# A change to a kernel

A Trainium2 kernel in raw Bass. Each change is traced through the code before it is run; then its result is given, and at the end why.

## The inputs

From the reference program:

~~~python
D_MODEL = 1024
BATCH = 1
SEQ = 512
DEPTH = 2
GRID_W = 64
CTX_LEN = 256
QBLK = 128
ROPE_THETA = 10000.0
EPS = 1e-6
POOL_GROUPS = 4
POOL_CH = 64
POOL_DIM = POOL_GROUPS * POOL_CH
POOL_WINDOWS = (2, 4, 8, 16)
HEAD_DIM = 64
GQA_HEADS = 12
GQA_KV_HEADS = 4
GQA_GROUP = GQA_HEADS // GQA_KV_HEADS
GQA_Q_DIM = GQA_HEADS * HEAD_DIM
GQA_KV_DIM = GQA_KV_HEADS * HEAD_DIM
L0_IN = POOL_DIM + GQA_Q_DIM + 2 * GQA_KV_DIM
L0_MIX = POOL_DIM + GQA_Q_DIM
MLA_HEADS = 8
MLA_NOPE = 64
MLA_ROPE = 32
MLA_QK = MLA_NOPE + MLA_ROPE
MLA_V = 64
MLA_Q_LORA = 384
MLA_KV_LORA = 256
NA_HEADS = 8
NA_HEAD_DIM = 64
NA_DIM = NA_HEADS * NA_HEAD_DIM
NA_ROWS = 8
NA_COLS = 16
L1_IN = MLA_Q_LORA + MLA_KV_LORA + MLA_ROPE + 3 * NA_DIM
L1_MIX = MLA_HEADS * MLA_V + NA_DIM
FFN_DIM = -(-8 * D_MODEL // (3 * 256)) * 256
DEPTH_2 = 1
N_HEADS = D_MODEL // HEAD_DIM
N_MOBA = N_HEADS // 4
N_FOX = (N_HEADS - N_MOBA) // 2
N_DIL = N_HEADS - N_MOBA - N_FOX
N_ALIBI = N_MOBA + N_DIL
def setup_inputs(seed=0):
    out = dict(first_inputs(seed))
    for name, value in second_inputs(seed + 1).items():
        if name != "x":
            out[name + "_2"] = value
    return out
def setup_inputs(seed=0):
    import zlib
    import numpy as np
    out = dict(_drawn_inputs(seed))
    spreads = {}
    factors = {'l0_norm_mix': 3.039,
     'l0_pool_scale': 3.076,
     'l0_q_gain': 8.0,
     'l0_k_gain': 8.0,
     'l1_norm_mix': 6.691,
     'l1_mla_q_a_gain': 8.0,
     'l1_mla_kv_a_gain': 4.081,
     'l1_mla_q_gain': 8.0,
     'l1_mla_k_gain': 8.0,
     'l1_na_q_gain': 8.0,
     'l1_na_k_gain': 8.0,
     'l1_na_rpb': 8.0,
     'attn_norm_2': 2.983,
     'q_gain_2': 6.324,
     'k_gain_2': 6.273,
     'out_gain_2': 37.494,
     'mlp_norm_2': 10.606}
    for name, (base, spread) in spreads.items():
        noise = np.random.default_rng([zlib.crc32(name.encode()), seed]).standard_normal(out[name].shape)
        drawn = base * np.exp(spread * noise) if base else spread * noise
        out[name] = jnp.asarray(drawn.astype(out[name].dtype))
    for name, factor in factors.items():
        out[name] = (out[name] * factor).astype(out[name].dtype)
    return out
~~~

## The kernel

This version passes the check below. Parts that the changes do not touch are left out, as marked.

~~~python
from contextlib import ExitStack
import numpy as np
import concourse.bass as bass
from concourse import mybir
ALU = mybir.AluOpType
ACT = mybir.ActivationFunctionType
F32 = mybir.dt.float32
F32R = mybir.dt.float32r
AX_X = mybir.AxisListType.X
P = 128
D = 1024
KD = D // P
TX, TC = 512, 256
T = TX + TC
# ... lines 15 to 29 left out
RING = 4
X_ONLY = ((0, TX),)
X_CTX = ((0, TX), (TX, TC))
def shape_tables():
# ... lines 34 to 56 left out
    rope = np.stack([np.cos(a0), np.sin(a0)], 1).astype(np.float32)
# ... lines 58 to 61 left out
    icnt = np.zeros((P, 2, T), np.float32)
    for g, w in enumerate(POOL_W):
        for lo_t, n in ((0, TX), (TX, TC)):
            t = np.arange(n)
            cnt = np.clip(t - w // 2 + w, 0, n) - np.clip(t - w // 2, 0, n)
            icnt[64 * (g % 2):64 * (g % 2) + 64, g // 2, lo_t:lo_t + n] = 1.0 / cnt
# ... lines 68 to 84 left out
    return {"mats": mats, "rope": rope, "tokrope": tokrope, "icnt": icnt, "namask": namask, "band": band, "sel": sel}
# ... lines 86 to 90 left out
def build(nc, A, out):
    with ExitStack() as ctx:
# ... lines 93 to 102 left out
        raw = sb("raw", [P, RING, KD, P])
# ... lines 104 to 107 left out
        ssq = sb("ssq", [P, T])
        rt = sb("rt", [P, 2, TX])
        vreg = sb("vreg", [P, 2 * T])
        rope = sb("rope", [P, 2, TX])
# ... lines 112 to 128 left out
        pad_dram = nc.dram_tensor("rpb_padded", (NAH * 15, 47), F32, kind="Internal").ap()
        hhi = big_a[:, 0:KD * T].rearrange("p (k t) -> p k t", k=KD)
        hlo = big_a[:, KD * T:].rearrange("p (k t) -> p k t", k=KD)
        ahi = big_b[:, 0:KD * T].rearrange("p (k t) -> p k t", k=KD)
        alo = big_b[:, KD * T:].rearrange("p (k t) -> p k t", k=KD)
        af, bf = plain_a[:], plain_b[:]
        def part(base, at, *dims):
            n = int(np.prod(dims))
            v = base[:, at:at + n]
            if len(dims) == 1:
                return v
            return v.rearrange("p (a b) -> p a b", a=dims[0])
        ident, ones_d, blk64, ones_q, ones_kv, rot64 = (mats[:, i, :] for i in range(6))
        halves = vrow[:, 0, :]
# ... lines 143 to 151 stand in the diff
        ckvn, cqn = part(bf, 8192, 2, T), part(bf, 9728, 3, TX)
        mqT, mkT = part(af, 0, MH, TX), part(af, MH * TX, MH, T)
        o1 = part(af, 10240, 4, TX)
        mvx, mvc = part(bf, 10240, 4, 512), part(vreg, 0, 2, 512)
        tab_a, tab_b = part(af, 4096, 4, 768), part(af, 0, 4, 512)
        namask, rpb_rows = ssq[:], arow[:].rearrange("p a b -> p (a b)").rearrange("p (a b) -> p a b", a=4)
        ot12, nrm2 = rope, vreg[:, 1024:1024 + TX]
        craw = part(vreg, 0, 3, TX)
        krbuf = ssq
        invb, invt = ssq[:, 0:TX], stat[:, 2, 0:16]
        krr, krsq = part(ssq, 0, 6, MROPE), part(ssq, 192, 6, MROPE)
        krt = [part(ssq, 384 + 128 * i, 4, MROPE) for i in range(2)]
        krb, krs = ssq[:, 640:646], ssq[:, 648:654]
        tcos, tsin = (part(rope[:, 0, :], 128 * i, 4, MROPE) for i in range(2))
        rgain = [rope[:, 0, 256 + MROPE * i:256 + MROPE * i + MROPE] for i in range(2)]
        cosg = [part(rope[:, 1, :], 256 * i, 4, MROPE) for i in range(2)]
        sing = [part(rope[:, 1, :], 256 * i + 128, 4, MROPE) for i in range(2)]
        wkv1 = rt[:].rearrange("p a b -> p (a b)")
        kvraw = part(bf, 5120, 2, T)
        q2T, k2T, v2 = part(bf, 0, 8, TX), part(bf, 4096, 8, TX), part(bf, 8192, 4, D)
        ot3 = part(af, 0, 2, TX)
        foxtab = af[:, 1024:1024 + 7680].rearrange("p (a b c) -> p a b c", a=3, b=2)
        slopetab = [rt, part(af, 8704, 2, TX)]
        band0, sel = part(af, 9728, TX), part(af, 10240, N_FOX, P)
        diag3, ssg3 = part(af, 11008, TX), part(af, 11520, TX)
# ... lines 177 to 179 left out
        rsm12 = rt[0:8, 0, :].rearrange("p (a b) -> p a b", a=4)
        rsm3 = rope[0:8, 1, :].rearrange("p (a b) -> p a b", a=4)
        sqg = [ssq[:, 0:TX], arow[:, 0, :]]
        nrm3 = part(bf, 4096, KD, TX)
        fhi = big_b[:, 0:4096].rearrange("p (k t) -> p k t", k=KD)
        flo = big_b[:, 4096:8192].rearrange("p (k t) -> p k t", k=KD)
        gsig = part(vreg, 0, 3, TX)
        cum = rope[:, 0, :]
        lsig = rope[:, 1, :]
        xtok = part(af, 0, 6, D)
        ostage = part(af, 0, 4, D)
        zpad, zrow = part(bf, 0, 47), part(bf, 128, 31)
# ... lines 192 to 217 left out
        landed = [sem(f"landed{i}") for i in range(RING)]
        raw_free = [sem(f"raw_free{i}") for i in range(RING)]
# ... lines 220 to 222 left out
        gfree = [sem(f"gfree{i}") for i in range(4)]
        plan = {}
        cnt = {"r": 0, "u": 0, "g": 0, "a": 0}
        ring_dmas = []
        ring_total = []
        unit_ring = []
        def use_ring(n_dmas=1):
            r = cnt["r"]
            cnt["r"] += 1
            before = ring_total[r - RING] if r >= RING else 0
            ring_total.append(before + 16 * n_dmas)
            return r
        def plan_unit(key, split=True, n_dmas=1, r=None):
# ... lines 236 to 238 left out
            if split:
                u = cnt["u"]
                cnt["u"] += 1
                unit_ring.append(r)
            plan[key] = (u, r, cnt["g"])
            cnt["g"] += 1
        def plan_aux(key, group=None):
            if group is None:
                group = cnt["g"]
                cnt["g"] += 1
            plan[key] = (cnt["a"], group)
            cnt["a"] += 1
            return group
        def plan_ada(l, i):
            for q in range(4):
                plan_unit(("ada", l, i, q), split=False)
                if q:
                    cnt["g"] -= 1
                    plan["ada", l, i, q] = plan["ada", l, i, q][:2] + (cnt["g"] - 1,)
# ... lines 258 to 268 left out
        def plan_inputs(st, units, vts, sums, two=(), ada=(), deferred=None):
# ... lines 270 to 272 left out
            for n in range(len(units) + 2):
                if n < len(units):
                    plan_unit((st, "U", n), True, 2 if n in two else 1, early)
                    early = None
                    seq.append(("U", n))
# ... lines 278 to 292 left out
                if n - 2 in sums and sums[n - 2]["rope"]:
                    plan_aux((st, "R", n - 2))
                    seq.append(("R", n - 2))
            plan[st, "seq"] = seq
        def item(s, dst, gain, n, mat, rope=False, raw_at=None, start=True, stop=True, members=None, parts=None):
            return dict(parts=parts, s=s, dst=dst, gain=gain, n=n, mat=mat, rope=rope, raw=raw_at,
                        start=start, stop=stop, members=members)
        VC = {}
        at = 0
        for name, n in (("c", 8), ("c_ctx", 8), ("an2", 8), ("mn2", 8), ("pscale", 2), ("qa", 3), ("kva", 2),
                        ("og2", 8), ("q2", 8), ("k2", 8), ("q0", 1), ("k0", 1), ("nq", 1), ("nk", 1),
                        ("mq", 1), ("mk", 1)):
            VC[name] = at
            at += n
        VROWS2 = at
# ... lines 308 to 316 stand in the diff
            a = 6 * (t // 3) + t % 3
            L0_COLS[n] = [(256 + HD * a, HD), (256 + HD * (a + 3), HD)]
            S0[n] = item(2 + t, q0T[:, t], vc("q0"), T, blk64, rope=True)
        ADA_IN0 = [(0, 4 + i) for i in range(8)]
# ... lines 321 to 326 stand in the diff
            early = None
            n_dmas = 5 if key == ("wout", 0) else 1
            for m in range(KD):
                plan_unit(key + (m,), n_dmas=n_dmas, r=early)
                early = None
                if 0 < m <= len(ada) and ada[m - 1]:
                    plan_aux(("adaT",) + ada[m - 1])
                if m < len(ada) and ada[m]:
                    early = use_ring(n_dmas)
                    plan_ada(*ada[m])
        def plan_wout(l):
            plan_square(("wout", l), ADA_WOUT0 if l == 0 else ())
        def plan_ffn(l, chunks, gated):
            for c, (f0, nf) in enumerate(chunks):
# ... lines 341 to 383 left out
        OT_TILES0 = part(bf, PB, 2, T)
# ... lines 385 to 451 left out
        class Pairs:
            def __init__(self, st, units, per, lag, banks, wide, spread):
# ... lines 454 to 458 left out
                self.use = {}
# ... lines 460 to 478 left out
            def take(self, key):
                self.use[key] = len(self.use)
            def bank(self, key):
                b = self.use[key] % 2
# ... lines 483 to 497 left out
        PA0 = Pairs("att0", pair_units(), 6, 1, 1, T, X_CTX)
        for n in range(PA0.n + 3):
            t = PA0.last_of(n - 2)
            if t is not None:
                PA0.take(("sums", t))
            t = PA0.last_of(n - 3)
            if t is not None:
                for i in range(2):
                    PA0.take(("spread", t, i))
            if 2 <= n < PA0.n + 2:
                PA0.take(("pv", n - 2))
# ... lines 509 to 542 left out
        PH = {}
# ... lines 544 to 546 left out
        stage_sems("set", "cond", "tables", "zero", "rows", "cols", "xload", "padrow", "pad", "poolw", "poolz",
                   "silu", "b", "icnt", "band", "steps", "mats", "cszero", "adasel", "halves", "tri")
        stage_sems("in0", "pooling", "pooled", "pooly", "pooldone")
# ... lines 550 to 565 left out
        def input_counts(sums, vts):
            n = len(sums)
            stops = sum(1 for it in sums.values() if it["stop"])
            ropes = sum(1 for it in sums.values() if it["rope"])
            return (len(vts), len(vts), n, stops, stops, ropes)
        shared_sems(("in_vcopy", "in_vdone", "in_square", "in_std", "in_normed", "in_rotated"),
                    [("in0", input_counts(S0, L0_V)), ("in1", input_counts(S1, range(4))),
                     ("in2", input_counts(S2, range(8)))])
        shared_sems(("pair_scores", "pair_max", "pair_prob", "pair_turned", "pair_pta", "pair_ptd", "pair_pv", "pair_ofree",
                     "pair_rs", "pair_rst", "pair_rsm", "pair_rb", "pair_nrm", "pair_hi", "pair_lo"),
                    [(C.st, (C.n, 2 * C.n, 2 * C.n, len(C.by), C.n_act, C.n_dve, C.n, len(C.use), C.tiles, C.tiles, C.tiles)
                      + (C.tiles * len(C.spread),) * 2 + n_split) for C, n_split in ((PA0, (12, 12)), (PA1, (0, 0)), (PA2, (4, 4)), (PA3, (8, 8)))])
# ... lines 578 to 583 left out
        def when(what, count):
            return PH[what], count + BASE.get(what, 0)
        def product_of(key, j=0):
            u, r, _ = plan[key]
            if u is None:
                return raw_free[r % RING], r // RING + 1
# ... lines 590 to 592 left out
        def group_of(key):
            return plan[key][-1]
        def release(ins, key):
            return ins.then_inc(gfree[group_of(key) % 4], 1)
        def free(eng, key):
            eng.sem_inc(gfree[group_of(key) % 4], 1)
        def ps(key, n=T, rows=P):
            return G[group_of(key) % 4][0:rows, 0:n]
        block = ctx.enter_context(nc.Block())
        @block.sync
        def _(sp):
            def load_ada(l, i, q):
                w = A[f"l{l}_ada_w"].rearrange("(k p) n -> p k n", p=P)
                r = plan["ada", l, i, q][1]
                if r >= RING:
                    sp.wait_ge(raw_free[r % RING], r // RING)
                sp.dma_start(raw[:, r % RING].rearrange("p (a b) c -> p a (b c)", a=2),
                             w[:, 2 * q:2 * q + 2, 512 * i:512 * i + 512]).then_inc(landed[r % RING], 16)
            with nc.allow_non_contiguous_dma(reason="small vectors"):
# ... lines 612 to 618 left out
                for q in range(RING):
# ... lines 620 to 623 left out
            def load(r, blocks, j=0, rows=KD):
                if r >= RING:
                    sp.wait_ge(raw_free[r % RING], r // RING + j)
                at = 0
                for src, width in blocks:
                    ins = sp.dma_start(raw[:, r % RING, 0:rows, at:at + width], src)
                    ins.then_inc(landed[r % RING], 16)
# ... lines 631 to 636 left out
            def inputs(st, name, cols, ada_groups=()):
                w = columns(name) if len(A[name].shape) == 2 else A[name].rearrange("a (k p) n -> p (a k) n", p=P)
                for n in range(len(cols)):
                    if n == 0 or n > len(ada_groups):
                        load(plan[st, "U", n][1], [(w[:, :, c:c + m], m) for c, m in cols[n]])
                    if n < len(ada_groups):
                        load(plan[st, "U", n + 1][1], [(w[:, :, c:c + m], m) for c, m in cols[n + 1]])
# ... lines 644 to 656 left out
            def paired_rows(m):
# ... lines 658 to 660 left out
                if r >= RING:
                    sp.wait_ge(raw_free[r % RING], r // RING)
                sp.dma_start(raw[:, r % RING, 0:2, :], columns("l0_w_out")[:, 0:2, cols]).then_inc(landed[r % RING], 16)
                for h in range(2):
                    for g in range(2):
                        sp.dma_start(raw[HD * h:HD * h + HD, r % RING, 2 + 3 * g:5 + 3 * g, :],
                                     heads[h][:, g, :, cols]).then_inc(landed[r % RING], 16)
# ... lines 668 to 695 left out
            inputs("in0", "l0_w_in", L0_COLS, ADA_IN0)
# ... lines 697 to 699 left out
            sp.wait_ge(*when(("in0", "rotated"), 8))
            sp.dma_start(wkv1, wkv[:, 1, :]).then_inc(PH["lat", "wkv"], 16)
            inputs("in1", "l1_w_in", L1_COLS)
            for i, (w, width) in enumerate(((wq[:, 0], 768), (wq[:, 1], 768), (wq[:, 2], 768), (wkv[:, 0], 1024))):
                r = LATW[i]
                sp.wait_ge(raw_free[r % RING], r // RING)
                sp.dma_start(raw[:, r % RING].rearrange("p a b -> p (a b)")[:, 0:width],
                             w).then_inc(landed[r % RING], 16)
# ... lines 708 to 724 left out
        def _(pool):
# ... lines 726 to 733 left out
            pool.tensor_copy(zpad[0:NAH * 15, 8:39], zrow[0:NAH * 15, ::-1]).then_inc(PH["set", "pad"], 1)
# ... lines 735 to 737 left out
            def lower(u, j=0):
                r = unit_ring[u]
                pool.wait_ge(hi_done, u + 1 + 4 * j)
                pool.tensor_tensor(wlo[:, u % 2], raw[:, r % RING], whi[:, u % 2].bitcast(F32),
                                   ALU.subtract).then_inc(raw_free[r % RING], 1)
# ... lines 743 to 751 left out
            def rope_gains():
                pool.wait_ge(*when(("lat", "cos"), 16))
                pool.wait_ge(*when(("lat", "gain"), 32))
                for g, c, s in zip(rgain, cosg, sing):
                    pool.tensor_tensor(c, tcos, g.rearrange("p (o c) -> p o c", o=1).broadcast_to([P, 4, MROPE]), ALU.mult)
                    gh = g.rearrange("p (o b h c) -> p o b h c", o=1, b=2, h=2)
                    for half in range(2):
                        ins = pool.tensor_tensor(rope_half(s, half), rope_half(tsin, half),
                                                 gh[:, :, :, 1 - half, :].broadcast_to([P, 4, 2, 8]), ALU.mult)
                ins.then_inc(PH["lat", "table"], 1)
            def local_tables():
                for t in range(4):
                    for h in range(2):
# ... lines 765 to 777 left out
                        for v, table in enumerate((tab_a[:, slot, 0:TC], tab_a[:, slot, 2 * TC:3 * TC],
                                                   tab_b[:, slot, TC:2 * TC])):
                            mask = namask[:, TC * v:TC * v + TC].rearrange("p (b r c) -> p b r c", b=4, r=8)
                            ins = pool.tensor_tensor(table.rearrange("p (b r c) -> p b r c", b=4, r=8), rel, mask, ALU.add)
# ... lines 782 to 798 left out
            def fox_tables(head):
# ... lines 800 to 802 left out
                for qt in range(4):
# ... lines 804 to 806 left out
                    ins = pool.tensor_tensor(table[:, P * qt:P * qt + P], row[:, P * qt:P * qt + P], tri, ALU.add)
# ... lines 808 to 812 left out
            def causal_tables():
                pool.wait_ge(unit_done, plan["in2", "U", 27][0] + 1)
# ... lines 815 to 819 left out
                    fox_tables(head)
                add_squares(0)
                for head in range(4, 6):
                    fox_tables(head)
                pool.wait_ge(*when(("att3", "max"), 2 * 4 * 3))
                slope_tables(6)
                slope_tables(7)
                add_squares(1)
            first = {k: plan[k][0] for k in (("up", 0, 0, 0), ("down", 0, 2, 0), ("wout", 0, 0), ("wout", 1, 0),
                                             ("in2", "U", 0), ("wout", 2, 0))}
            first["in1"] = plan["in1", "U", 0][0]
            pool_steps = [0]
            def pooled(ins):
                pool_steps[0] += 1
# ... lines 834 to 840 stand in the diff
                pooled(pool.tensor_tensor(pb[:, 2:L - 1], pa[:, 1:L - 2], pa[:, 3:L], ALU.add))
            def wider_sums():
                pooled(pool.tensor_tensor(pa[:, 4:L - 3], pb[:, 2:L - 5], pb[:, 6:L - 1], ALU.add))
                pooled(pool.tensor_tensor(pb[:, 8:L - 7], pa[:, 4:L - 11], pa[:, 12:L - 3], ALU.add))
            def window_means(i, half):
                rows = slice(HD * half, HD * half + HD)
                sums = pb if half else pa
                for t0, w, p0 in ((0, TX, 8), (TX, TC, 24 + TX)):
                    d = dT[rows, i, t0:t0 + w]
                    pooled(pool.tensor_tensor(d, sums[rows, p0:p0 + w], d, ALU.mult))
# ... lines 851 to 874 stand in the diff
            for u in range(first["down", 0, 2, 0], first["in1"] + 6):
                lower(u)
            rope_gains()
            for u in range(first["in1"] + 6, first["wout", 1, 0]):
                lower(u)
            local_tables()
            lower(first["wout", 1, 0])
            lower(first["wout", 1, 0] + 1)
            lower(first["wout", 1, 0] + 2)
            lower(first["wout", 1, 0] + 3)
            lowers(first["wout", 1, 0] + 4, first["in2", "U", 0])
            for u in range(first["in2", "U", 0], first["in2", "U", 0] + 8):
                lower(u)
            pool.wait_ge(*when(("set", "band"), 16))
            pool.wait_ge(*when(("att2", "nrm"), 4))
            slope_tables(0)
            for u in range(first["in2", "U", 0] + 8, first["wout", 2, 0] + 2):
# ... lines 892 to 895 left out
            lowers(first["wout", 2, 0] + 4, cnt["u"])
        @block.scalar
        def _(act):
            n_split = cnt["u"]
            def upper(u, j=0):
                r = unit_ring[u]
                act.wait_ge(landed[r % RING], ring_total[r] + 16 * j)
                if u >= 2:
                    act.wait_ge(unit_done, u - 1 + 4 * j)
                act.activation(whi[:, u % 2], raw[:, r % RING], ACT.Copy).then_inc(hi_done, 1)
# ... lines 906 to 912 left out
            def ada(l, i):
# ... lines 914 to 918 left out
                release(act.activation(arow[:, turn % 2, :], G[group_of(key) % 4][:, 0:512], ACT.Copy), key)
            def residual_square(i, m, n):
                act.wait_ge(*when((f"res{i}", "x"), m + 1))
                if m >= 2:
                    act.wait_ge(*when((f"res{i}", "ssq"), m - 1))
# ... lines 924 to 931 left out
            def norm(i, ranges, shift):
# ... lines 933 to 936 left out
                act.wait_ge(gfree[group_of(("norm", i)) % 4], group_of(("norm", i)) // 4 + 1)
                act.sem_inc(PH[f"norm{i}", "std"], 1)
# ... lines 939 to 944 left out
            def inputs(st, sums, vts, n_units, other, prefetch=True, ada_groups=(), deferred=None):
                vs = sorted(vts)
                done_std = 0
                for n in range(n_units + 1):
                    if n == 1 and deferred is not None:
                        deferred_root(deferred)
                    if n < n_units:
                        key = (st, "U", n)
# ... lines 953 to 1033 left out
            def pair_attention():
                C = PA0
                for n in range(C.n + 4):
                    turned_copy(C, n - 1, 0)
                    exponentials(C, n)
                    turned_copy(C, n - 1, 2)
                    t = C.last_of(n - 3)
                    if t is not None:
                        for i, (t0, wi) in enumerate(X_CTX):
                            act.wait_ge(*when(("att0", "nrm"), 2 * t + i + 1))
                            act.activation(hhi[:, 2 + t, t0:t0 + wi], nrm0[:, t0:t0 + wi],
                                           ACT.Copy).then_inc(PH["att0", "hi"], 1)
            def latent_rows():
# ... lines 1047 to 1050 left out
                for n in range(LAT + 2):
                    key = ("lat", "rows", n)
                    latent = n < LAT_Q
                    if n < LAT:
                        act.wait_ge(*auxiliary(key))
                        for r in LATW[0:3] if n == LAT_Q - 1 else LATW[3:] if n == LAT - 1 else ():
                            act.sem_inc(raw_free[r % RING], 1)
# ... lines 1058 to 1224 left out
            with nc.allow_non_contiguous_dma(reason="small vectors"):
# ... lines 1226 to 1228 left out
                act.dma_start(rope[:], A["rope"][:, 0:2]).then_inc(PH["set", "tables"], 16)
# ... lines 1230 to 1249 left out
                act.dma_start(dT, A["icnt"]).then_inc(PH["set", "icnt"], 16)
# ... lines 1251 to 1258 left out
                    act.wait_ge(*auxiliary("vec"))
                    act.dma_start(halves[0:12], A["mats"][0:12, 6]).then_inc(PH["set", "halves"], 16)
                for m in XIN_AFTER[i]:
                    residual_square(0, m, T)
            root_table()
            upper(0)
            upper(1)
            norm(0, X_CTX, lambda k, q: mod[:, 0, k, q:q + 1])
            def pool_tile(i):
                def f(key):
                    g = ps(key)
                    act.activation(upad[:, i, 8:8 + TX], g[:, 0:TX], ACT.Copy)
                    ins = act.activation(upad[:, i, 24 + TX:24 + T], g[:, TX:T], ACT.Copy)
# ... lines 1272 to 1282 stand in the diff
            norm(2, X_CTX, lambda k, q: mod[:, 1, k, q:q + 1])
            act.dma_start(rope[:, 0, 0:256], A["tokrope"]).then_inc(PH["lat", "cos"], 16)
            for i, name in enumerate(("l1_mla_q_gain", "l1_mla_k_gain")):
                act.dma_start(rgain[i], bass.AP(A[name].tensor, HD, [[0, P], [1, MROPE]])).then_inc(PH["lat", "gain"], 16)
            def kr_rows(key):
                g = ps(key)
                ins = act.activation(krbuf[HD:MQK, :], g[HD:MQK, :], ACT.Copy)
                ins.then_inc(PH["in1", "kr"], 1)
                act.wait_ge(*when(("in1", "kr"), 1))
                free(act, key)
            inputs("in1", S1, (14, 15, 16, 17), 18, {5: kr_rows}, prefetch=False)
            latent_rows()
            act.wait_ge(*when(("lat", "tok"), LAT))
            act.dma_start(namask, A["namask"].rearrange("p a b -> p (a b)")).then_inc(PH["att2", "mask"], 16)
# ... lines 1297 to 1320 left out
            act.wait_ge(unit_done, plan["in2", "U", 27][0] + 1)
# ... lines 1322 to 1328 left out
        def _(pe):
            def take_group(g):
                if g >= 4:
                    pe.wait_ge(gfree[g % 4], g // 4)
            def unit(key, rhi, rlo, ranges, k_tiles=KD, j=0, h_ready=None, between={}):
                u, r, g = plan[key]
                pe.wait_ge(raw_free[r % RING], r // RING + 1 + j)
                if g >= 4:
                    pe.wait_ge(gfree[g % 4], g // 4 + j)
# ... lines 1338 to 1349 left out
            def first_units(keys, ranges_of, h_ready, rhs=(hhi, hlo), order=range(KD), after=0):
                for key in keys:
                    _, r, g = plan[key]
                    pe.wait_ge(raw_free[r % RING], r // RING + 1)
# ... lines 1354 to 1367 left out
            def ada(l, i):
                g = plan["ada", l, i, 0][2]
                take_group(g)
                for q in range(4):
                    r = plan["ada", l, i, q][1]
                    pe.wait_ge(landed[r % RING], ring_total[r])
                    w = raw[:, r % RING].rearrange("p (a b) c -> p a (b c)", a=2)
# ... lines 1375 to 1378 left out
                    mm.then_inc(raw_free[r % RING], 1)
            def ada_turn(l, i):
# ... lines 1381 to 1383 left out
                pe.wait_ge(gfree[group_of(key) % 4], group_of(key) // 4 + 1)
# ... lines 1385 to 1390 left out
            def latent_rows():
                for r in LATW:
                    pe.wait_ge(landed[r % RING], ring_total[r])
                pe.wait_ge(*when(("lat", "wkv"), 16))
                flat = [raw[:, r % RING].rearrange("p a b -> p (a b)") for r in LATW]
# ... lines 1396 to 1426 left out
            def norm(i, n):
                a, g = plan["norm", i]
                pe.wait_ge(*when((f"res{i}", "ssq"), KD))
                take_group(g)
                for t in range(n // P):
                    mm = pe.matmul(G[g % 4][:, t:t + 1], ssq[:, P * t:P * t + P], ones_d[:, 0:1], start=True, stop=True)
# ... lines 1433 to 1440 left out
            def mean_squares(i):
                a, g = plan["norm", i]
                pe.wait_ge(*when((f"res{i}", "ssq"), KD))
                take_group(g)
                for t in range(4):
                    mm = pe.matmul(G[g % 4][:, t:t + 1], ssq[:, P * t:P * t + P], ones_d[:, 0:1], start=True, stop=True)
# ... lines 1447 to 1453 left out
            def inputs(st, sums, vts, rhs, n_units, ranges_of, h_ready=None, deferred=None):
                vs = sorted(vts)
                for op, n in plan[st, "seq"]:
# ... lines 1457 to 1462 left out
                    if op == "U":
                        if deferred is not None and n < 2:
                            unit((st, "U", n), rhs[0], rhs[1], ranges_of(n), h_ready=h_ready if n == 0 else None,
                                 between=late_norm(deferred) if n else {})
                        elif n == 0:
                            first_units([(st, "U", 0), (st, "U", 1)], ranges_of, h_ready)
                        elif n > 1:
                            unit((st, "U", n), rhs[0], rhs[1], ranges_of(n))
# ... lines 1471 to 1494 left out
            def all_groups(g_done):
                for q in range(4):
                    uses = (g_done - q + 3) // 4
                    if uses > 0:
                        pe.wait_ge(gfree[q], uses)
            def pair_bank(C, key):
                if C.use[key] >= 2:
                    pe.wait_ge(*when((C.st, "ofree"), C.use[key] - 1))
# ... lines 1503 to 1557 left out
            def pair_attention():
                C = PA0
                pe.wait_ge(*when(("set", "halves"), 16))
                for n in range(C.n + 4):
                    pair_scores(C, n)
                    pair_sums(C, C.last_of(n - 2))
                    pair_spread(C, C.last_of(n - 3), rsm0)
                    pair_turn(C, n - 1, 0)
                    pair_turn(C, n - 1, 1)
                    pair_values(C, n - 2)
                    pair_turn(C, n - 1, 2)
# ... lines 1569 to 1655 left out
                else:
                    pe.wait_ge(*when(("set", "tables"), 16))
                    pe.wait_ge(*when(("set", "rows"), 16 * 24))
                    a, g = plan["vec"]
                    pe.transpose(G[g % 4][:, 0:P], vrow[:, 0, :], ident)
                    aux(pe.transpose(G[g % 4][:, P:P + VROWS2], vrow[0:VROWS2, 1, :], ident[0:VROWS2, 0:VROWS2]))
                    pe.wait_ge(*when(("set", "xload"), 32))
                for m in XIN_AFTER[i]:
                    a, g = plan["xin", m]
                    take_group(g)
                    for t in range(6):
                        mm = pe.transpose(G[g % 4][:, P * t:P * t + P], xtok[:, t, P * m:P * m + P], ident)
                    aux(mm)
            pe.wait_ge(*when(("set", "mats"), 16))
# ... lines 1670 to 1687 stand in the diff
            wout(0, (hhi, hlo), X_CTX)
            norm(1, T)
            ffn(0, FFN_CHUNKS, X_CTX, ("norm1", "h"))
            norm(2, T)
            inputs("in1", S1, (14, 15, 16, 17), (hhi, hlo), 18,
                   lambda n: X_ONLY if n < 3 or 6 <= n < 10 else X_CTX, h_ready=("norm2", "h"))
            pe.wait_ge(*when(("in1", "normed"), 2))
            latent_key_rows()
            latent_rows()
            pe.wait_ge(*when(("lat", "vcopy"), 6))
            all_groups(group_of(("lat", "turn", LAT - 1)) + 1)
            plain_attention(PA1, rsm12)
            pe.wait_ge(*when(("in1", "vdone"), 4))
            pe.wait_ge(*when(("in1", "normed"), 10))
            pe.wait_ge(*when(("att1", "ofree"), len(PA1.use)))
            plain_attention(PA2, rsm12)
            pe.wait_ge(*when(("att2", "ofree"), len(PA2.use)))
# ... lines 1705 to 1712 left out
            pe.wait_ge(*when(("in2", "vdone"), 8))
            pe.wait_ge(*when(("in2", "cum"), 1))
            all_groups(group_of(("in2", "U", 27)) + 1)
            causal_attention()
            pe.wait_ge(*when(("att3", "ofree"), len(PA3.use)))
# ... lines 1718 to 1729 left out
        def _(dve):
# ... lines 1731 to 1744 left out
            def modulation_gain(l, s):
                key = ("adaT", l, (24 * s + 15) // 4)
                dve.wait_ge(gfree[group_of(key) % 4], group_of(key) // 4 + 1)
# ... lines 1748 to 1751 left out
            def sum_squares(i, m, n):
                dve.wait_ge(*when((f"res{i}", "sq"), m + 1))
                if m == 0:
                    ins = dve.tensor_copy(ssq[:, 0:n], sq[:, 0, 0:n])
                else:
                    dve.wait_ge(*when((f"res{i}", "ssq"), m))
                    ins = dve.tensor_tensor(ssq[:, 0:n], ssq[:, 0:n], sq[:, m % 2, 0:n], ALU.add)
                ins.then_inc(PH[f"res{i}", "ssq"], 1)
            def norm(i, ranges, gain, shift):
# ... lines 1761 to 1772 left out
                for k in range(KD + 1):
                    if k < KD:
                        if k >= 2:
                            dve.wait_ge(*when((f"norm{i}", "h"), k - 1))
                        for q, (t0, w) in enumerate(ranges):
                            ins = dve.scalar_tensor_tensor(out=tmp[:, k % 2, t0:t0 + w], in0=xT[:, k, t0:t0 + w],
# ... lines 1779 to 1784 left out
                    if k >= 1:
                        dve.wait_ge(*when((f"norm{i}", "hi"), k))
                        for q, (t0, w) in enumerate(ranges):
                            ins = dve.scalar_tensor_tensor(out=hlo[:, k - 1, t0:t0 + w], in0=tmp[:, (k - 1) % 2, t0:t0 + w],
# ... lines 1789 to 1802 left out
            def inputs(st, sums, vts, n_units, vdst, extra=None, ada_groups=(), evacuate={}):
                vs = sorted(vts)
                done = rotated = 0
                for n in range(1, n_units + 2):
# ... lines 1807 to 1814 left out
                    if n - 1 in sums and sums[n - 1]["stop"]:
# ... lines 1816 to 1820 left out
                        dve.wait_ge(gfree[group_of(key) % 4], group_of(key) // 4 + 1)
                        members = it["members"] or [(qr[:, it["s"] % 2, 0:w], it["dst"][:, 0:w], it["gain"])]
                        for src, dst, gain in members:
                            ins = dve.scalar_tensor_tensor(out=dst, in0=src, scalar=gain, in1=rs,
# ... lines 1825 to 1827 left out
                    if n - 2 in sums and sums[n - 2]["rope"]:
                        it, key = sums[n - 2], (st, "R", n - 2)
                        dve.wait_ge(*auxiliary(key))
                        if rotated:
                            dve.wait_ge(*when((st, "rotated"), rotated))
                        rotated += 1
                        release(dve.tensor_tensor(rt[:, 0, :], ps(key, TX), rope[:, 1, :], ALU.mult), key)
                        link(dve.tensor_tensor(rt[:, 1, :], it["dst"][:, 0:TX], rope[:, 0, :], ALU.mult))
                        dve.wait_ge(gfree[group_of(key) % 4], group_of(key) // 4 + 1)
                        dve.tensor_tensor(it["dst"][:, 0:TX], rt[:, 1, :], rt[:, 0, :],
                                          ALU.add).then_inc(PH[st, "rotated"], 1)
# ... lines 1839 to 1863 left out
            def pair_masked(C, t, rsm):
# ... lines 1865 to 1872 left out
                dve.sem_inc(PH[C.st, "ofree"], 1)
            def pair_copies(C, n):
# ... lines 1875 to 1883 left out
                if 0 <= m < C.n:
                    dve.wait_ge(*when((C.st, "pv"), m + 1))
                    dve.tensor_copy(C.units[m]["out"], C.bank(("pv", m))[:, 0:P]).then_inc(PH[C.st, "ofree"], 1)
            def pair_attention():
                C = PA0
                for n in range(C.n + 5):
                    pair_evacuate(C, n)
                    pair_reciprocals(C, C.last_of(n - 1))
                    pair_masked(C, C.last_of(n - 2), rsm0)
                    t = C.last_of(n - 3)
                    if t is not None:
                        for i, (t0, wi) in enumerate(X_CTX):
                            dve.wait_ge(*when(("att0", "rb"), 2 * t + i + 1))
                            dve.tensor_tensor(nrm0[:, t0:t0 + wi], OT_TILES0[:, t % 2, t0:t0 + wi],
                                              C.bank(("spread", t, i))[:, 0:wi], ALU.mult).then_inc(PH["att0", "nrm"], 1)
                            dve.wait_ge(*when(("att0", "nrm"), 2 * t + i + 1))
                            dve.sem_inc(PH["att0", "ofree"], 1)
                    t = C.last_of(n - 4)
                    if t is not None:
                        for i, (t0, wi) in enumerate(X_CTX):
                            dve.wait_ge(*when(("att0", "hi"), 2 * t + i + 1))
                            dve.tensor_tensor(hlo[:, 2 + t, t0:t0 + wi], nrm0[:, t0:t0 + wi],
                                              hhi[:, 2 + t, t0:t0 + wi].bitcast(F32),
                                              ALU.subtract).then_inc(PH["att0", "lo"], 1)
                    pair_copies(C, n - 1)
# ... lines 1909 to 1913 left out
            def rotated_rows(t, x, cos, sin):
                dve.tensor_tensor(t[0], x, cos, ALU.mult)
                for half in range(2):
                    ins = dve.tensor_tensor(rope_half(t[1], half), rope_half(x, 1 - half), rope_half(sin, half), ALU.mult)
# ... lines 1918 to 1929 left out
            def latent_rows():
                latent_key_rows()
                for n in range(LAT):
# ... lines 1933 to 1936 left out
                    t = [part(tmp[:, n % 2, :], 256 * b, MH, MROPE) for b in range(2)]
# ... lines 1938 to 1940 left out
                    dve.wait_ge(gfree[group_of(key) % 4], group_of(key) // 4 + 1)
# ... lines 1942 to 1963 left out
            def plain_output(C, t, out_at, o, sums):
                dve.wait_ge(*when((C.st, "rb"), t + 1))
                dve.wait_ge(*when((C.st, "ofree"), C.use["pv", 4 * t + 3] + 1))
                dve.tensor_tensor(out_at, o, sums, ALU.mult).then_inc(PH[C.st, "nrm"], 1)
                dve.wait_ge(*when((C.st, "nrm"), t + 1))
                dve.sem_inc(PH[C.st, "ofree"], 1)
# ... lines 1970 to 1994 left out
            def causal_attention():
                C = PA3
                slopes = 0
                for n in range(C.n + 10):
# ... lines 1999 to 2008 left out
                    if n in FOX_TURN:
# ... lines 2010 to 2015 left out
                        dve.sem_inc(PH["att3", "ofree"], 1)
                    pair_masked(C, C.last_of(n - 3), rsm3)
                    at = C.last_of(n - 4)
                    if at is not None:
                        dve.wait_ge(*when(("att3", "rb"), at + 1))
                        dve.wait_ge(*when(("att3", "ofree"), C.use["pv", 4 * at + 3] + 1))
# ... lines 2022 to 2026 left out
                        dve.sem_inc(PH["att3", "ofree"], 1)
                    at = C.last_of(n - 6)
                    for gi in group_end(at) if at is not None else ():
# ... lines 2030 to 2032 left out
                        dve.sem_inc(PH["att3", "ofree"], 1)
# ... lines 2034 to 2044 left out
                    for gi in group_end(at) if at is not None else ():
# ... lines 2046 to 2053 left out
                        dve.sem_inc(PH["att3", "ofree"], 1)
# ... lines 2055 to 2067 left out
            def residual(key, m, ranges, gate, j=0, dyn=False):
                g = group_of(key) % 4
                for q, (t0, w) in enumerate(ranges):
                    x = xT[:, bass.ds(j * 4 + m, 1), t0:t0 + w] if dyn else xT[:, m:m + 1, t0:t0 + w]
                    src = G[g][:, t0:t0 + w].rearrange("p (a t) -> p a t", a=1)
                    if gate is None:
                        ins = dve.tensor_tensor(x, src, x, ALU.add)
                    else:
                        ins = dve.scalar_tensor_tensor(out=x, in0=src, scalar=gate(m, q, j, dyn), in1=x,
# ... lines 2077 to 2102 left out
            def ffn(l, chunks, ranges, gate, last_i):
# ... lines 2104 to 2106 left out
                for c, (f0, nf) in enumerate(chunks):
# ... lines 2108 to 2113 left out
                    def gated_turn(j):
                        for b in range(2):
# ... lines 2116 to 2123 left out
                            dve.sem_inc(gfree[gg], 1)
                            dve.sem_inc(gfree[gu], 1)
# ... lines 2126 to 2129 left out
                    def plain_turn(j):
                        for b in range(4):
# ... lines 2132 to 2137 left out
                            dve.sem_inc(gfree[g], 1)
# ... lines 2139 to 2151 left out
                    else:
                        with dve.Fori(0, 2) as j:
                            for b in range(4):
                                key = ("down", l, c, b)
                                dve.wait_ge(*product_of(key, j))
                                residual(key, b, ranges, gate, j, dyn=True).then_inc(gfree[group_of(key) % 4], 1)
# ... lines 2158 to 2176 left out
            dve.sem_inc(PH["set", "cols"], 1)
# ... lines 2178 to 2186 left out
                    free(dve, key)
                    if m >= 1:
                        sum_squares(0, m - 1, T)
            sum_squares(0, KD - 1, T)
            ada_columns(0, 3)
            modulation_gain(0, 0)
            with nc.allow_non_contiguous_dma(reason="edges"):
                mark(dve.memset(upad[:], 0.0))
            dve.wait_ge(dve_step, chain[0])
            norm(0, X_CTX, lambda k, q: amix[:, 0, k, q:q + 1], lambda k, q: mod[:, 0, k, q:q + 1])
            def v0_tile(i, key):
                dst = v0[:, :, P * i:P * i + P]
                release(dve.tensor_copy(dst, ps(key).rearrange("p (a b) -> p a b", a=6)), key)
# ... lines 2200 to 2205 stand in the diff
                ins = dve.scalar_tensor_tensor(out=hlo[:, i, :], in0=ps(key), scalar=vc("pscale", i),
                                               in1=hhi[:, i, :].bitcast(F32), op0=ALU.mult, op1=ALU.subtract)
# ... lines 2208 to 2214 stand in the diff
            ffn(0, FFN_CHUNKS, X_CTX, gate_of(0, 40), 2)
            modulation_gain(1, 0)
            modulation_gain(1, 1)
            norm(2, X_CTX, lambda k, q: amix[:, 2, k, q:q + 1], lambda k, q: mod[:, 1, k, q:q + 1])
            def nv_tile(i, key):
                release(dve.tensor_copy(nv[:, :, P * i:P * i + P], ps(key).rearrange("p (a b) -> p a b", a=6)), key)
                dve.wait_ge(gfree[group_of(key) % 4], group_of(key) // 4 + 1)
                dve.sem_inc(PH["in1", "vdone"], 1)
            inputs("in1", S1, (14, 15, 16, 17), 18, nv_tile)
            latent_rows()
            latent_attention()
            local_attention()
            residual_tiles(lambda m: ("wout", 1, m), 3, X_ONLY, gate_of(1, 16))
# ... lines 2228 to 2230 left out
            dve.wait_ge(gfree[group_of(("spread", 4)) % 4], group_of(("spread", 4)) // 4 + 1)
            def v2_tile(i, key):
# ... lines 2233 to 2235 left out
                dve.wait_ge(gfree[group_of(key) % 4], group_of(key) // 4 + 1)
                dve.sem_inc(PH["in2", "vdone"], 1)
# ... lines 2238 to 2243 left out
            def scaled_unit(n):
                key = ("in2", "U", n)
# ... lines 2246 to 2264 left out
            for t in range(4):
                dve.wait_ge(*auxiliary(("xout", t)))
                dve.tensor_copy(ostage[:, t, :], G[group_of(("xout", t)) % 4][:]).then_inc(PH["fin", "copy"], 1)
# ... lines 2268 to 2293 left out
~~~

## The check

Each version is built for the chip and then run in the instruction-level simulator with its race detector on. The run must end, and the outputs must be finite and agree with the reference within bounds. A version can fail by a data race, a semaphore race, a deadlock, NaN or inf, wrong values, a read of memory that it has not written, or a refusal by the build. The simulator fills memory that was never written with NaN and refuses most reads of bytes that still belong to an earlier tile.

## Change 1, to the kernel above

~~~diff
--- before.py
+++ after.py
@@ -143,9 +143,9 @@
         q0T, k0T = part(bf, 0, 6, T), part(bf, 6 * T, 2, T)
         PB = 8 * T
         UPW = 8 + TX + 8 + 8 + TC + 8
-        upad, ptmp = part(bf, PB, 2, UPW), part(bf, PB + 2 * UPW, 2, UPW)
-        dT = part(bf, PB + 4 * UPW, 2, T)
-        nrm0, rsm0 = part(bf, PB + 2 * T, T), part(bf, PB + 3 * T, 6, P)
+        nrm0, rsm0 = part(bf, PB + 2 * T, T), part(ssq, 0, 6, P)
+        dT, upad = part(bf, PB + 3 * T, 2, T), part(bf, PB + 5 * T, 2, UPW)
+        wsum = [v.rearrange("p a b -> p (a b)")[:, 0:UPW] for v in (rt, rope)]
         v0 = part(vreg, 0, 6, GKV * HD)
         nqT, nkT = part(bf, 0, 4, TX), part(bf, 4 * TX, 4, T)
         nv = part(bf, 5120, 6, NAH * HD)
@@ -308,9 +308,9 @@
         def vc(name, i=0):
             return vcol[:, 1, VC[name] + i:VC[name] + i + 1]
         plan_norm(0)
-        S0, L0_Q, L0_POOL, L0_V = {}, range(4, 10), (2, 3), (10, 11)
-        L0_COLS = {0: [(1024, 128)], 1: [(1152, 128)], 2: [(0, 128)], 3: [(128, 128)],
-                   10: [(1280, 128)], 11: [(1408, 128)]}
+        S0, L0_Q, L0_V, L0_POOL = {}, range(2, 8), (8, 9), (10, 11)
+        L0_COLS = {0: [(1024, 128)], 1: [(1152, 128)], 10: [(0, 128)], 11: [(128, 128)],
+                   8: [(1280, 128)], 9: [(1408, 128)]}
         for i in range(2):
             S0[i] = item(i, k0T[:, i], vc("k0"), T, blk64, rope=True)
         for t, n in enumerate(L0_Q):
@@ -321,6 +321,7 @@
         ADA_WOUT0 = [(1, i) for i in range(7)]
         ADA_DOWN0 = [None] + [(1, 7 + i) for i in range(5)]
         plan_inputs("in0", L0_COLS, L0_V, S0, two=L0_Q, ada=ADA_IN0)
+        IN0_END = cnt["g"]
         plan_aux(("pool", 0))
         plan_aux(("pool", 1))
         def plan_square(key, ada=()):
@@ -834,7 +835,7 @@
                 ins.then_inc(PH["in0", "pooling"], 1)
                 pool.wait_ge(PH["in0", "pooling"], pool_steps[0])
             L = UPW
-            pa, pb = ptmp[:, 0], ptmp[:, 1]
+            pa, pb = wsum
             def window_sums(i):
                 u = upad[:, i]
                 pooled(pool.tensor_tensor(pa[:, 1:L], u[:, 1:L], u[:, 0:L - 1], ALU.add))
@@ -851,24 +852,17 @@
                     pooled(pool.tensor_tensor(d, d, upad[rows, i, p0:p0 + w], ALU.subtract))
             for u in range(0, first["wout", 0, 0] + 2):
                 lower(u)
-                if u == 6:
-                    for i in range(2):
-                        key = ("in0", "U", L0_POOL[i])
-                        pool.wait_ge(gfree[group_of(key) % 4], group_of(key) // 4 + 1)
-                    pool.wait_ge(*when(("set", "icnt"), 16))
-                    window_sums(0)
-                if u in (7, 8, 10, 11):
-                    pool.wait_ge(raw_free[unit_ring[u] % RING], unit_ring[u] // RING + 1)
-                if u in (7, 8):
-                    window_means(0, u - 7)
-                if u == 8:
-                    window_sums(1)
-                if u == 9:
+            pool.wait_ge(*when(("set", "icnt"), 16))
+            pool.wait_ge(*when(("in0", "rotated"), 8))
+            for i in range(2):
+                key = ("in0", "U", L0_POOL[i])
+                pool.wait_ge(gfree[group_of(key) % 4], group_of(key) // 4 + 1)
+                window_sums(i)
+                if i:
                     wider_sums()
-                if u in (10, 11):
-                    window_means(1, u - 10)
-                if u == 11:
-                    pool.sem_inc(PH["in0", "pooled"], 1)
+                window_means(i, 0)
+                window_means(i, 1)
+                pool.sem_inc(PH["in0", "pooled"], 1)
             for u in range(first["wout", 0, 0] + 2, first["up", 0, 0, 0]):
                 lower(u)
             lowers(first["up", 0, 0, 0], first["down", 0, 2, 0])
@@ -1272,11 +1266,11 @@
                     release(ins, key)
                 return f
             inputs("in0", S0, L0_V, 12, {n: pool_tile(i) for i, n in enumerate(L0_POOL)}, ada_groups=ADA_IN0)
+            pair_attention()
             for i in range(2):
                 key = ("pool", i)
                 act.wait_ge(*auxiliary(key))
                 act.activation(hhi[:, i, :], ps(key), ACT.Copy, scale=vc("pscale", i)).then_inc(PH["in0", "pooly"], 1)
-            pair_attention()
             wout(0, 1, T)
             norm(1, X_CTX, lambda k, q: mod[:, 0, 24 + k, q:q + 1])
             ffn(0, FFN_CHUNKS, X_CTX, 2)
@@ -1670,18 +1664,20 @@
             ada_turn(0, 3)
             norm(0, T)
             inputs("in0", S0, L0_V, (hhi, hlo), 12, lambda n: X_CTX, h_ready=("norm0", "h"))
-            pe.wait_ge(*when(("in0", "pooled"), 1))
+            pe.wait_ge(*when(("in0", "rotated"), 8))
+            pe.wait_ge(*when(("in0", "vdone"), 2))
+            all_groups(IN0_END)
+            pair_attention()
+            pe.wait_ge(*when(("in0", "pooled"), 2))
             pe.wait_ge(*when(("set", "poolw"), 64))
             for i in range(2):
                 a, g = plan["pool", i]
+                if g % 4 == 3:
+                    pe.wait_ge(*when(("att0", "ofree"), len(PA0.use)))
                 take_group(g)
                 for t0, w in X_CTX:
                     mm = pe.matmul(G[g % 4][:, t0:t0 + w], poolw[:, i, :], dT[:, i, t0:t0 + w], start=True, stop=True)
                 aux(mm)
-            pe.wait_ge(*when(("in0", "rotated"), 8))
-            pe.wait_ge(*when(("in0", "vdone"), 2))
-            all_groups(group_of(("pool", 1)) + 1)
-            pair_attention()
             pe.wait_ge(*when(("att0", "lo"), 12))
             pe.wait_ge(*when(("att0", "ofree"), len(PA0.use)))
             pe.wait_ge(*when(("in0", "pooldone"), 2))
@@ -2200,6 +2196,7 @@
                 dve.wait_ge(gfree[group_of(key) % 4], group_of(key) // 4 + 1)
                 dve.sem_inc(PH["in0", "vdone"], 1)
             inputs("in0", S0, L0_V, 12, v0_tile, None, ADA_IN0)
+            pair_attention()
             for i in range(2):
                 key = ("pool", i)
                 dve.wait_ge(*when(("in0", "pooly"), i + 1))
@@ -2208,7 +2205,6 @@
                 ins.then_inc(PH["in0", "pooldone"], 1)
                 dve.wait_ge(*when(("in0", "pooldone"), i + 1))
                 free(dve, key)
-            pair_attention()
             residual_tiles(lambda m: ("wout", 0, m), 1, X_CTX, gate_of(0, 16), ADA_WOUT0)
             modulation_gain(0, 1)
             norm(1, X_CTX, lambda k, q: amix[:, 1, k, q:q + 1], lambda k, q: mod[:, 0, 24 + k, q:q + 1])
~~~

### Trace

1. Hunks in order.
- Layout: `nrm0` stays at bf PB+2T; `rsm0` moves to `ssq`; `dT` and `upad` move; `ptmp` goes and `wsum` views `rt` and `rope`.
- `L0_Q`, `L0_V`, `L0_POOL`, `L0_COLS`: unit order becomes k, q, v, pool.
- `IN0_END` records `cnt["g"]`.
- Pool queue: `pa, pb = wsum`; window work moves after the lowers; two `pooled` increments.
- ACT, PE, DVE: the pool projection moves behind `pair_attention`; PE gets `all_groups(IN0_END)`, a wait for `pooled` 2 and an `ofree` wait when g % 4 == 3.

2. Layout in elements. T = 768, PB = 6144, UPW = 800. `q0T` 0–4608, `k0T` 4608–6144, `OT_TILES0` 6144–7680, `nrm0` 7680–8448, `dT` 8448–9984, `upad` 9984–11584. No two overlap, so window work may run beside attention. `mvx` and `v2` already reach 12288 in bf, so the end is inside. Do other attention tiles live above 9216? Their definitions are left out. The printed names place nothing of attention 0 there. Keeping `rsm0` in bf would have pushed `upad` to 12352, past 12288, which accounts for its move.

3. `rsm0 = part(ssq, 0, 6, P)` needs 768 columns and `ssq` has T = 768. Before it, PE reads `ssq` in `norm(0)`; DVE writes `rsm0` in attention, long after it consumed in0 products that depend on norm 0. After it, DVE's `sum_squares(1, 0)` overwrites `ssq`, but DVE has waited `("att0", "rb")` for both spreads of each tile, and the spreads are the readers. `ssq` is already a matmul operand with `ones_d`, and `rsm12` sits in the similar tensor `rt`. Closed.

4. `wsum`: `rt` and `rope` are [P, 2, 512], flattened to 1024, cut to 800. Both hold in0 data: `release(dve.tensor_tensor(rt[:, 0, :], ps(key, TX), rope[:, 1, :]...` and the next two lines. The final add increments `rotated`. S0 has 2 + 6 = 8 rope items, and Pool waits `rotated` 8 before `window_sums(0)`. The last add reads `rt` and follows every `rope` read, guarded by the gfree wait and `link`. No stale rotation reads remain.

5. Who writes `rt` next? SP: `sp.wait_ge(*when(("in0", "rotated"), 8))` then `sp.dma_start(wkv1, ...)`, with `wkv1` equal to all of `rt`. That wait alone does not cover Pool's new writes. But SP reaches it behind earlier loads, each with `sp.wait_ge(raw_free[r % RING], r // RING + j)`. The feed-forward units before in1 have raw slots freed by `lower`, and Pool issues those lowers after the window block, whose steps each end with `pool.wait_ge(PH["in0", "pooling"], pool_steps[0])`. Loads for wout 0 and the feed-forward are in the left-out lines 697–699; ring numbering places them before in1. With four slots, the last feed-forward load needs lowers far beyond `first["wout",0,0] + 2`. So the wkv DMA comes after the window sums.

6. `rope` next: ACT DMAs `tokrope` and the gains after `norm(2)`. ACT has waited `auxiliary(("pool", i))`, whose matmul follows PE's `pooled` 2, itself after Pool's last step. `rope_gains` is later on Pool. Since ACT issues that overwrite before its own in1 work, in1 likely does not depend on the old table.

7. Window arithmetic. i = 0: pair sums in pa, four-sums in pb; means of half 0 from pa, half 1 from pb (windows 2, 4). i = 1: `window_sums(1)` rewrites both after the waited means; `wider_sums` makes pa 8-sums and pb 16-sums. First writes are pa[1:800] and pb[2:799]; reads are pa 1–800, pb 2–799, then pa[4:797]. Means read 8–520 and 536–792; the pb 16-sums cover 8–793. Nothing unwritten is read. `icnt` is waited, and `upad` tiles come through gfree of units 10 and 11, with the halo memset by DVE before norm 0. The removed `raw_free` waits watched Pool's own lowers. The Trainium skill (GPSIMD engine reference) warns that consecutive Pool instructions do not synchronise the cores; each window step carries its own completion wait.

8. Unit order. Columns: pool 0 and 128 at 10, 11; q from `256 + HD * a` with t = 0..5 from 2..7; k 1024, 1152; v 1280, 1408 at 8, 9. All twelve keys exist. Destinations follow t. `two=L0_Q` follows the SP block counts at n = 2..7. The `early` line for two DMAs is left out, but it served n = 4..8 under the old order. Does dense summing hurt `qr[:, s % 2]`? s runs 0..7 consecutively, and q units already ran back to back. Pool tiles use the `{n: pool_tile(i)}` dictionary, and ACT's loop runs to n = 12, covering unit 11.

9. Deadlock? Pool lowers through wout unit 1, needing `upper` 12 and 13, whose prefetch is left out but needed by the same lower range before. It then waits for DVE rotations and ACT pool tiles, neither of which needs later lowers. PE enters attention needing `rotated` 8, `vdone` 2 and groups below `IN0_END`; none needs Pool windows. ACT and DVE both finish attention before the projection, matching PE. `pooled` receives 1 + 1 = 2. The projection's aux numbers are the next two after in0, and no auxiliary product is printed within attention, so the count stays in step.

10. Groups: `IN0_END` is the count before both pool groups, so `all_groups` waits exactly for earlier ones. The old bound would have waited for groups not yet produced; the new one does not.

11. PSUM: can the pool matmul hit a bank still read by attention? The Trainium skill's PSUM page says colliding engines on one bank and quadrant raise an error. The `C.bank` definition is left out; the g % 4 == 3 branch ties it to G[3], with pv, sums and spread reads, and waits for every `ofree`. For the other G tiles, scores are consumed before probabilities, and turned copies before the last pv product, which PE itself issued. DVE's n−4 stage reads only SBUF. Afterwards `take_group` is already met, and wout follows `pooldone` 2, `lo` 12 and `ofree`.

12. `hhi[:, 0:2]` and `hlo` are now written after attention; all in0 matmuls reading them are finished, and attention writes slots 2..7. wout waits `pooldone`, covering both halves.

13. No fault follows from the printed lines. The riskiest access is Pool's scratch in `rt` against SP's wkv DMA, closed by the `raw_free` chain through the later lowers. Remaining doubt rests on unseen attention buffers and bank mapping. The forecast is a pass.

Verdict before the run: it passes the check (chance of passing: 82 in 100).

### Result

The version passed the check.

## Why change 1 passed

A near version failed with a data race:

~~~text
PsumBankConflict: PSUM bank conflict (core 0): DVE READ(G3) and the earlier PE WRITE(G3) both use PSUM bank 6, partitions 0-31, and nothing orders them: the earlier instruction is PE instruction #1628 and engine DVE is only synchronized with PE instructions through #1624.
Prior Instruction I-7212 :  PE Matmult wait:S[gfree3]>=16 out=[dt.float32@G3_set:[[1024, 128], [1, 512]]] in=[dt.float32@plain_b_50_set+9216:[[12288, 128], [1, 512]], dt.float32@poolw_set+128:[[256, 128], [1, 128]]] start_tensor_calc=True stop_tensor_calc=True tile_size=(128, 128) tile_position=(0, 0) 
[cut]
~~~

From that version to this one:

~~~diff
--- before.py
+++ after.py
@@ -1673,4 +1673,6 @@
             for i in range(2):
                 a, g = plan["pool", i]
+                if g % 4 == 3:
+                    pe.wait_ge(*when(("att0", "ofree"), len(PA0.use)))
                 take_group(g)
                 for t0, w in X_CTX:
~~~

The place most easily broken is G3. PE now issues the pool projection straight after `pair_attention()`, while DVE may still be reading attention results in G3. `pair_bank` waits only for `C.use[key] - 1`, so when PE leaves attention the reads of the last two uses are unconfirmed. These are the two spreads of the last tile, since `PA0.take(("spread", t, i))` comes last. `take_group` does not help: `gfree` counts only the planned groups, and those were already drained by `all_groups(IN0_END)`.

The added `pe.wait_ge(*when(("att0", "ofree"), len(PA0.use)))` requires every such read to be finished.

The near version lacks that line, and its message shows the gap. The PE matmul waits only `S[gfree3]>=16`, so it is group 67. It reads `plain_b` at 9216, which is `dT[:, 1]`, and `poolw` at 128, so it is pool 1. A DVE read of G3 shares bank 6 with it. That read is likely the `nrm0` multiply from `C.bank(("spread", t, i))`; the message does not name it.

The deciding rule is the message's: nothing orders the two accesses. The skill's PSUM page agrees that TensorE and VectorE must be kept apart per bank and quadrant. In the starting kernel the projection preceded attention, and `all_groups(group_of(("pool", 1)) + 1)` covered its banks.

The trace in hindsight. The forecast was right. Step 11 decided it: it asked whether the pool matmul meets a bank still being read and closed it with the wait for every `ofree`. It did not count the two unconfirmed last uses, and step 13 ranked the `rt` scratch above this spot. Step 11 rested on the left-out `C.bank` and pair code, step 5 on the left-out SP loads, step 8 on the left-out `early` line, and step 2 on unseen attention buffers. The pass settles these doubts for the simulator; a chip was not run. The message confirms step 2's placing of `dT` (8448 + 768 = 9216) and a row of 12288.

To carry over. When a matmul into a shared PSUM tile moves behind a phase that reuses that tile under another semaphore, check that it waits for that phase's last reads, because the tile's own free count may already be satisfied.
